# A change to a kernel

A Trainium2 kernel in Tile for eight cores. Each change is traced through the code before it is run; then its result is given, and at the end why.

## The inputs

From the reference program:

~~~python
D_MODEL = 1024
BATCH = 1
SEQ = 512
DEPTH = 1
N_HEADS_A = 8
HEAD_DIM = 64
N_KV_GROUPS = 2
Q_PER_GROUP = N_HEADS_A // N_KV_GROUPS
D_ATTN = N_HEADS_A * HEAD_DIM
D_KV = N_KV_GROUPS * HEAD_DIM
CMP_BLOCK = 32
CMP_STRIDE = 16
CMP_HIDDEN = 256
SLC_BLOCK = 64
N_SELECT = 16
N_LOCAL = 2
WINDOW = 512
Q_CHUNK = 128
ATTN_SCALE = HEAD_DIM ** -0.5
NEG = -1e30
FORCE_SCORE = 1e4
D_RNN = D_MODEL
N_RNN_BLOCKS = 16
RNN_BLOCK = D_RNN // N_RNN_BLOCKS
CONV_WIDTH = 4
LRU_C = 8.0
D_FF = 4 * D_MODEL
EPS = 1e-6
IN_SIZES = (D_ATTN, D_KV, D_KV, D_KV, D_KV, D_KV, D_KV, N_HEADS_A * 3, D_RNN, D_RNN, D_MODEL, D_MODEL)
IN_SPLITS = tuple(int(v) for v in np.cumsum(IN_SIZES)[:-1])
D_IN = int(sum(IN_SIZES))
kernel_name = "hybrid_nsa_rglru_gated_block"
~~~

The reference program's inputs, by name, type and shape, before any split over the cores:

~~~text
x: bfloat16 [1, 512, 1024]
norm1_w: bfloat16 [1, 1024]
w_in: bfloat16 [1, 1024, 5400]
cmp_pos_k: bfloat16 [1, 32, 64]
cmp_pos_v: bfloat16 [1, 32, 64]
cmp_k_w1: bfloat16 [1, 2048, 256]
cmp_k_w2: bfloat16 [1, 256, 64]
cmp_v_w1: bfloat16 [1, 2048, 256]
cmp_v_w2: bfloat16 [1, 256, 64]
conv_w: bfloat16 [1, 4, 1024]
conv_b: bfloat16 [1, 1024]
lru_w_a: bfloat16 [1, 16, 64, 64]
lru_b_a: bfloat16 [1, 1024]
lru_w_i: bfloat16 [1, 16, 64, 64]
lru_b_i: bfloat16 [1, 1024]
lru_lambda: bfloat16 [1, 1024]
w_up_attn: bfloat16 [1, 512, 1024]
w_up_rnn: bfloat16 [1, 1024, 1024]
w_out: bfloat16 [1, 1024, 1024]
norm2_w: bfloat16 [1, 1024]
mlp_w1: bfloat16 [1, 1024, 4096]
mlp_w2: bfloat16 [1, 4096, 1024]
final_norm_w: bfloat16 [1024]
~~~

## The kernel

This version passes the check below.

~~~python
import concourse.bass as bass
import concourse.tile as tile
from concourse import mybir
ALL = ("core_a", "core_b", "hbm")
BF = mybir.dt.bfloat16
F32 = mybir.dt.float32
AF = mybir.ActivationFunctionType
OP = mybir.AluOpType
AX = mybir.AxisListType
NEG = -1e30
EPS = 1e-6
GROUPS = [list(range(8))]
def input_shard_spec():
    return {
        "conv_w": (None, None, ALL),
        "conv_b": (None, ALL),
        "lru_w_a": (None, ALL, None, None),
        "lru_b_a": (None, ALL),
        "lru_w_i": (None, ALL, None, None),
        "lru_b_i": (None, ALL),
        "lru_lambda": (None, ALL),
        "cmp_k_w1": (None, None, ("core_b", "hbm")),
        "cmp_v_w1": (None, None, ("core_b", "hbm")),
        "w_up_attn": (None, None, ALL),
        "w_up_rnn": (None, None, ALL),
        "mlp_w1": (None, None, ALL),
        "mlp_w2": (None, ALL, None),
    }
def kernel(tc, ins, outs):
    nc = tc.nc
    x, out = ins["x"][0], outs[0][0]
    w_in = ins["w_in"][0]
    pid = nc.sync.partition_id()
    grp = pid // 4
    ET = mybir.EngineType
    ordered = {ET.PE, ET.DVE, ET.Activation, ET.Pool, ET.SP}
    with tc.sbuf_pool(name="sb", bufs=1) as sb, tc.psum_pool(name="ps", bufs=1) as psp, tc.manual_schedule(engines=ordered):
        def T(name, shape, dt=BF, tag=None):
            return sb.tile(shape, dt, name=name, tag=tag or name)
        nbuf = {"z": 3, "s": 3, "o": 2}
        def ps(tag, shape=(128, 512), dt=F32):
            return psp.tile(list(shape), dt, name=tag, tag=tag, bufs=nbuf[tag])
        mm = nc.tensor.matmul
        act = nc.scalar.activation
        vts = nc.vector.tensor_scalar
        vtt = nc.vector.tensor_tensor
        stt = nc.vector.scalar_tensor_tensor
        nc.scalar.preload_act_table_set("natural_log_exp_and_others")
        ident = T("ident", [128, 128])
        nc.gpsimd.memset(ident[:], 1.0)
        nc.gpsimd.affine_select(ident[:], ident[:], pattern=[[-1, 128]], compare_op=OP.is_equal, fill=0.0, base=0, channel_multiplier=1)
        powc = T("powc", [128, 1], F32)
        nc.vector.memset(powc[:], -0.5)
        xt = T("xt", [128, 4, 1024], tag="B")
        for i in range(4):
            nc.sync.dma_start(out=xt[:, i, :], in_=x[i * 128:(i + 1) * 128, :])
        vecs = T("vecs", [24, 128])
        for i, t in enumerate((ins["norm1_w"][0], ins["norm2_w"][0], ins["final_norm_w"][:])):
            nc.scalar.dma_start(out=vecs[8 * i:8 * i + 8, :], in_=t.rearrange("(a b) -> a b", b=128))
        vecb = T("vecb", [32, 136])
        nc.gpsimd.dma_start(out=vecb[0:4, 0:128], in_=ins["conv_w"][0])
        for i, k in enumerate(("conv_b", "lru_b_a", "lru_b_i", "lru_lambda")):
            nc.gpsimd.dma_start(out=vecb[4 + i:5 + i, 0:128], in_=ins[k][:, :])
        pos = T("pos", [32, 128])
        nc.gpsimd.dma_start(out=pos[:, 0:64], in_=ins["cmp_pos_k"][0])
        nc.gpsimd.dma_start(out=pos[:, 64:128], in_=ins["cmp_pos_v"][0])
        def wload(dst, col, n):
            nc.sync.dma_start(out=dst, in_=w_in[:, bass.ds(col, n)].rearrange("(j p) c -> p j c", p=128))
        wqk = T("wqk", [128, 8, 2, 64])
        wload(wqk[:, :, 1, :], pid * 128 - grp * 448 + 768, 64)
        wload(wqk[:, :, 0, :], pid * 64, 64)
        wxr = T("wxr", [128, 8, 128])
        wload(wxr[:], pid * 128 + 1304, 128)
        wc = T("wc", [128, 8, 2, 64])
        wload(wc[:, :, 0, :], grp * 64 + 512, 64)
        wload(wc[:, :, 1, :], grp * 64 + 640, 64)
        wgr = T("wgr", [128, 8, 128])
        wload(wgr[:], pid * 128 + 2328, 128)
        cw1 = T("cw1", [128, 32, 64])
        wg3 = T("wg3", [128, 8, 3])
        wga = T("wga", [128, 8, 128])
        wgb = T("wgb", [128, 8, 128])
        xo = T("xo", [64, 1024])
        wua = T("wua", [128, 8, 128])
        wua_src = ins["w_up_attn"][0].rearrange("(h d) c -> d h c", d=64)
        wur = T("wur", [128, 8, 128])
        wo = T("wo", [128, 8, 1024])
        w1 = T("w1", [128, 8, 512])
        w2 = T("w2", [128, 4, 1024])
        def gate(dst, src):
            nc.vector.tensor_copy(dst, src)
        cw2k = T("cw2k", [128, 4, 128])
        cw2v = T("cw2v", [128, 4, 64])
        wa = T("wa", [128, 128])
        wi = T("wi", [128, 128])
        nc.vector.memset(wa[:], 0.0)
        nc.vector.memset(wi[:], 0.0)
        nc.vector.memset(cw2k[:], 0.0)
        nc.vector.memset(cw2v[:], 0.0)
        for t, k in ((wa, "lru_w_a"), (wi, "lru_w_i")):
            nc.gpsimd.dma_start(out=t[0:64, 0:64], in_=ins[k][0, 0])
            nc.gpsimd.dma_start(out=t[64:128, 64:128], in_=ins[k][0, 1])
        nc.gpsimd.dma_start(out=cw2k[0:64, :, 0:64], in_=ins["cmp_k_w2"][0].rearrange("(j p) c -> p j c", p=64))
        nc.gpsimd.dma_start(out=cw2v[64:128, :, :], in_=ins["cmp_v_w2"][0].rearrange("(j p) c -> p j c", p=64))
        onesd = T("onesd", [128, 128])
        nc.vector.memset(onesd[:], 1.0 / 1024.0)
        g4 = (nc.vector.partition_id() // 4) * 4
        xr = T("xr", [128, 515])
        nc.vector.memset(xr[:, 0:3], 0.0)
        hg = T("hg", [128, 32])
        nc.vector.memset(hg[:], 0.0)
        kcT = T("kcT", [128, 128])
        nc.vector.memset(kcT[:, 32:128], 0.0)
        vecp = ps("s", [128, 24], BF)
        nc.tensor.transpose(vecp[:], vecs[:], ident[0:24, 0:24])
        vec = T("vec", [128, 24], F32)
        nc.vector.tensor_copy(vec[:], vecp[:])
        n1w, n2w, fw = vec[:, 0:8], vec[:, 8:16], vec[:, 16:24]
        junk = T("junk", [128, 1024], tag="gel")
        ssq = T("ssq", [128, 4], F32)
        rstd = T("rstd", [128, 4], F32)
        xnT = T("xnT", [128, 8, 512])
        for h in range(2):
            for i in (2 * h, 2 * h + 1):
                act(junk[:], xt[:, i, :], AF.Square, accum_out=ssq[:, i:i + 1])
            for j2 in range(4):
                tp = ps("z" if j2 % 2 else "s", [128, 2, 256], BF)
                for e in range(2):
                    for i in range(2):
                        j = 2 * j2 + e
                        nc.tensor.transpose(tp[:, e, i * 128:(i + 1) * 128], xt[:, 2 * h + i, j * 128:(j + 1) * 128], ident[:])
                for e in range(2):
                    j = 2 * j2 + e
                    d = xnT[:, j, 256 * h:256 * h + 256]
                    if e == 1 and h == 1 and j2 == 3:
                        act(d, tp[:, e, :], AF.Copy, scale=n1w[:, j:j + 1])
                    else:
                        nc.vector.tensor_scalar_mul(d, tp[:, e, :], n1w[:, j:j + 1])
        msq = T("msq", [128, 4], F32)
        vts(msq[:], ssq[:], 1.0 / 1024.0, EPS, op0=OP.mult, op1=OP.add)
        nc.gpsimd.tensor_tensor(rstd[:], msq[:], powc[:, 0:1].to_broadcast([128, 4]), op=OP.pow)
        rhi, rlo = T("rhi", [128, 4]), T("rlo", [128, 4])
        nc.vector.tensor_copy(rhi[:], rstd[:])
        vtt(rlo[:], rstd[:], rhi[:], op=OP.subtract)
        rb = T("rb", [128, 512], F32)
        def row_broadcast():
            rbp = ps("s")
            for i in range(4):
                for n, r in enumerate((rhi, rlo)):
                    mm(rbp[:, 128 * i:128 * i + 128], lhsT=r[:, i:i + 1].to_broadcast([128, 128]), rhs=ident[:], start=(n == 0), stop=(n == 1))
            nc.scalar.copy(rb[:], rbp[:])
        def proj(lhs, tag="z"):
            p = ps(tag)
            for j in range(8):
                mm(p[:], lhsT=lhs(j), rhs=xnT[:, j, :], start=(j == 0), stop=(j == 7))
            return p
        def exchange(dst, src, **pattern):
            with tc.collective(replica_groups=GROUPS, shared_outs=[dst], sems=1) as cc:
                (recv,) = cc.sems
                inc = cc.remote_dma_broadcast_einops(dst, src, remote_sem=recv, **pattern)
                cc.wait_inc(recv, inc, acquire=[dst])
        GATHER = dict(repeat="R p f -> S p R f")
        SCATTER = dict(rearrange="R p S f -> S p R f")
        def gelu_x2(dst, xin, sq, inner, th):
            act(sq, xin, AF.Square)
            vts(sq, sq, 0.044715, 1.0, op0=OP.mult, op1=OP.add)
            vtt(inner, xin, sq, op=OP.mult)
            r = act(th, inner, AF.Tanh, scale=0.7978845608028654)
            stt(dst, in0=th, scalar=1.0, in1=xin, op0=OP.add, op1=OP.mult)
            return r
        qkp = ps("z")
        for h in range(2):
            for j in range(8):
                mm(qkp[:, 256 * h:256 * h + 256], lhsT=wqk[:, j, :, :], rhs=xnT[:, j, 256 * h:256 * h + 256], start=(j == 0), stop=(j == 7))
        row_broadcast()
        qT = T("qT", [128, 512])
        vtt(qT[:], qkp[:], rb[:], op=OP.mult)
        kvA = T("kvA", [64, 8, 512], tag="D")
        exchange(kvA[:], qT[64:128, :], **GATHER)
        gate(cw1[:, 0, 0:1], qT[:, 0:1])
        for lo, k in ((0, "cmp_k_w1"), (64, "cmp_v_w1")):
            nc.sync.dma_start(out=cw1[lo:lo + 64, :, :], in_=ins[k][0].rearrange("(a d) h -> d a h", d=64))
        wload(wg3[:], pid * 3 + 1280, 3)
        wload(wga[:], pid * 128 + 3352, 128)
        wload(wgb[:], pid * 128 + 4376, 128)
        vecq = ps("s", [128, 64], BF)
        nc.tensor.transpose(vecq[:, 0:8], vecb[0:8, 0:128], ident[0:8, 0:8])
        nc.tensor.transpose(vecq[:, 32:64], pos[:], ident[0:32, 0:32])
        xrp = proj(lambda j: wxr[:, j, :])
        vecc = T("vecc", [128, 8], F32)
        nc.vector.tensor_copy(vecc[:], vecq[:, 0:8])
        posT = T("posT", [128, 32])
        nc.vector.tensor_copy(posT[:], vecq[:, 32:64])
        cvw, cvb, ba, bi, lam = vecc[:, 0:4], vecc[:, 4:5], vecc[:, 5:6], vecc[:, 6:7], vecc[:, 7:8]
        cvd = T("cvd", [128, 4, 128])
        vtt(cvd[:], ident[:].unsqueeze(1).to_broadcast([128, 4, 128]), cvw.unsqueeze(2).to_broadcast([128, 4, 128]), op=OP.mult)
        sp8 = T("sp8", [128, 6], F32)
        nc.vector.tensor_scalar_mul(sp8[:, 0:1], lam, -1.0)
        vtt(sp8[:, 1:2], lam, sp8[:, 0:1], op=OP.min)
        act(sp8[:, 2:3], sp8[:, 1:2], AF.Exp)
        act(sp8[:, 3:4], sp8[:, 2:3], AF.Ln, bias=1.0)
        nc.scalar.preload_act_table_set("exp_and_others")
        vtt(xr[:, 3:515], xrp[:], rb[:], op=OP.mult)
        stt(sp8[:, 4:5], in0=sp8[:, 0:1], scalar=0.0, in1=sp8[:, 3:4], op0=OP.max, op1=OP.add)
        nc.vector.tensor_scalar_mul(sp8[:, 5:6], sp8[:, 4:5], -4.0)
        nc.vector.tensor_scalar_mul(sp8[:, 4:5], sp8[:, 4:5], 4.0)
        cpos, cneg = sp8[:, 4:5], sp8[:, 5:6]
        hb = T("hb", [128, 2], F32)
        nc.vector.tensor_scalar_mul(hb[:, 0:1], ba, 0.5)
        nc.vector.tensor_scalar_mul(hb[:, 1:2], bi, 0.5)
        cp = proj(lambda j: wc[:, j, :, :])
        xcp = ps("z")
        for i in range(4):
            mm(xcp[:], lhsT=cvd[:, i, :], rhs=xr[:, i:i + 512], start=(i == 0), stop=(i == 3))
        kcvc = T("kcvc", [128, 512])
        vtt(kcvc[:], cp[:], rb[:], op=OP.mult)
        xcb = T("xcb", [128, 512])
        act(xcb[:], xcp[:], AF.Identity, bias=cvb)
        kb = T("kb", [128, 31, 32])
        for hf in range(2):
            vtt(kb[:, :, hf * 16:hf * 16 + 16],
                kcvc[:, hf * 16:hf * 16 + 496].rearrange("p (n s) -> p n s", s=16),
                posT[:, hf * 16:hf * 16 + 16].unsqueeze(1).to_broadcast([128, 31, 16]), op=OP.add)
        mk = T("mk", [128, 128])
        nc.gpsimd.memset(mk[:], 0.0)
        nc.gpsimd.affine_select(mk[:], mk[:], pattern=[[-1, 128]], compare_op=OP.is_ge, fill=NEG, base=0, channel_multiplier=1)
        mt = T("mt", [128, 128])
        nc.gpsimd.memset(mt[:], 0.0)
        nc.gpsimd.affine_select(mt[:], mt[:], pattern=[[1, 128]], compare_op=OP.is_ge, fill=NEG, base=0, channel_multiplier=-1)
        kT = [T("ks", [128, 512]), T("kw", [128, 512])]
        vaug = T("vaug", [128, 4, 2, 65])
        hgl = T("hgl", [128, 4, 128])
        vcaug = T("vcaug", [128, 65])
        nc.gpsimd.memset(kT[0][64:128, :], 0.0)
        nc.gpsimd.memset(kT[1][64:128, :], 0.0)
        nc.gpsimd.memset(vaug[:, :, :, 64:65], 1.0)
        nc.gpsimd.memset(hgl[:], 0.0)
        nc.gpsimd.memset(vcaug[:, 64:65], 1.0)
        mtc = T("mtc", [128, 512])
        nc.gpsimd.memset(mtc[:], 0.0)
        nc.gpsimd.affine_select(mtc[:], mtc[:], pattern=[[1, 512]], compare_op=OP.is_ge, fill=NEG, base=-31, channel_multiplier=-16)
        mkc = T("mkc", [128, 4, 31])
        nc.gpsimd.memset(mkc[:], 0.0)
        nc.gpsimd.affine_select(mkc[:], mkc[:], pattern=[[128, 4], [-16, 31]], compare_op=OP.is_ge, fill=NEG, base=-31, channel_multiplier=1)
        grp_ = proj(lambda j: wgr[:, j, :])
        rp, ip = ps("z"), ps("z")
        mm(rp[:], lhsT=wa[:], rhs=xcb[:], start=True, stop=True)
        mm(ip[:], lhsT=wi[:], rhs=xcb[:], start=True, stop=True)
        tr, ti_ = T("tr", [128, 512], F32), T("ti", [128, 512], F32)
        u, av, bv = T("u", [128, 512], F32), T("av", [128, 512], F32), T("bv", [128, 512], F32)
        act(tr[:], rp[:], AF.Tanh, scale=0.5, bias=hb[:, 0:1])
        act(av[:], tr[:], AF.Exp, scale=cneg, bias=cneg)
        act(u[:], tr[:], AF.Tanh, scale=cpos, bias=cpos)
        act(ti_[:], ip[:], AF.Tanh, scale=0.5, bias=hb[:, 1:2])
        gr, g1, g2, g3 = (T(n, [128, 512], F32, tag=n) for n in ("gr", "g1", "g2", "g3"))
        gel = T("gel", [128, 512], F32)
        vtt(gr[:], grp_[:], rb[:], op=OP.mult)
        for a in range(2):
            nc.vector.tensor_copy(kT[a][0:64, :], kvA[:, bass.ds(g4 + 2 * a, 1), :].squeeze(1))
        vd = T("vd", [128, 512])
        for a in range(2):
            nc.vector.tensor_copy(vd[64 * a:64 * a + 64, :], kvA[:, bass.ds(g4 + 2 * a + 1, 1), :].squeeze(1))
        for lo in (0, 64):
            nc.sync.dma_start(out=wua[lo:lo + 64, :, :], in_=wua_src)
        nc.sync.dma_start(out=wur[:], in_=ins["w_up_rnn"][0].rearrange("(j p) c -> p j c", p=128))
        for c in range(2):
            nc.sync.dma_start(out=xo[32 * c:32 * c + 32, :], in_=x[bass.ds(pid * 32 + 256 * c, 32), :])
        negm = T("negm", [128, 3, 4])
        scm = T("scm", [128, 4, 31], F32)
        acc = T("acc", [128, 4, 64], F32)
        att = T("att", [128, 4, 64])
        attT = [T("attT0", [128, 128]), T("attT1", [128, 128])]
        den = T("den", [128, 2, 3, 2], F32)
        def row_max(a, qi):
            nk = 128 * (qi + 1)
            sp = ps("s")
            mm(sp[:, 0:nk], lhsT=qT[:, qi * 128:(qi + 1) * 128], rhs=kT[a][:, 0:nk], start=True, stop=False)
            mm(sp[:, nk - 128:nk], lhsT=ident[:], rhs=mk[:], start=False, stop=True)
            nc.vector.tensor_reduce(negm[:, a, qi:qi + 1], sp[:, 0:nk], axis=AX.X, op=OP.max, negate=True)
        def minus_max(dst, a, q0, q1, stop):
            for qi in range(q0 // 128, q1 // 128):
                o = qi * 128 - q0
                mm(dst[:, o:o + 128], lhsT=negm[:, a, qi:qi + 1].to_broadcast([128, 128]), rhs=ident[:], start=False, stop=stop and o + q0 + 128 == q1)
        hk, hv = ps("o", [128, 31]), ps("o", [128, 31])
        for a in range(32):
            for t, lo in ((hk, 0), (hv, 64)):
                mm(t[lo:lo + 64, :], lhsT=cw1[lo:lo + 64, a, :], rhs=kb[lo:lo + 64, :, a], start=(a == 0), stop=(a == 31), tile_position=(lo, lo))
        hx = T("hx", [128, 31], F32)
        nc.vector.tensor_copy(hx[0:64, :], hk[0:64, :])
        nc.vector.tensor_copy(hx[64:128, :], hv[64:128, :])
        hsq, hin, hth = (T(n, [128, 31], F32) for n in ("hsq", "hin", "hth"))
        gelu_x2(hg[:, 0:31], hx[:], hsq[:], hin[:], hth[:])
        hgA = T("hgA", [128, 8, 32])
        exchange(hgA[:], hg[:], **GATHER)
        vtp = ps("s", [128, 4, 128], BF)
        for i in range(4):
            nc.tensor.transpose(vtp[:, i, :], vd[:, 128 * i:128 * i + 128], ident[:])
        act(bv[:], av[:], AF.Square)
        nc.scalar.copy(vaug[:, :, :, 0:64], vtp[:].rearrange("p i (a d) -> p i a d", a=2))
        act(g1[:], gr[:], AF.Square)
        nc.scalar.preload_act_table_set("sqrt_and_others")
        for a in range(2):
            row_max(a, 0)
        stt(u[:], in0=bv[:], scalar=1.0, in1=u[:], op0=OP.add, op1=OP.mult)
        act(bv[:], u[:], AF.Sqrt, scale=0.25)
        nc.scalar.preload_act_table_set("exp_and_others")
        stt(ti_[:], in0=ti_[:], scalar=1.0, in1=xcb[:], op0=OP.add, op1=OP.mult)
        for a in range(2):
            row_max(a, 1)
        vts(g1[:], g1[:], 0.044715, 1.0, op0=OP.mult, op1=OP.add)
        vtt(g2[:], gr[:], g1[:], op=OP.mult)
        act(g3[:], g2[:], AF.Tanh, scale=0.7978845608028654)
        vtt(bv[:], bv[:], ti_[:], op=OP.mult)
        hs = T("hs", [128, 512], F32)
        rnT = [T("rnT0", [128, 256]), T("rnT1", [128, 256])]
        attA = [T(f"attA{c}", [128, 8, 128]) for c in range(2)]
        rnA = [T(f"rnA{c}", [128, 8, 256]) for c in range(2)]
        for c in range(2):
            sl = slice(256 * c, 256 * c + 256)
            nc.vector.tensor_tensor_scan(hs[:, sl], av[:, sl], bv[:, sl], 0.0 if c == 0 else hs[:, 255:256], op0=OP.mult, op1=OP.add)
            stt(gel[:, sl], in0=g3[:, sl], scalar=1.0, in1=gr[:, sl], op0=OP.add, op1=OP.mult)
            stt(rnT[c][:], in0=hs[:, sl], scalar=0.5, in1=gel[:, sl], op0=OP.mult, op1=OP.mult)
        exchange(rnA[0][:], rnT[0][:], **GATHER)
        exchange(rnA[1][:], rnT[1][:], **GATHER)
        gas, gbs = T("gas", [128, 512], F32), T("gbs", [128, 512], F32)
        gp = ps("s", [128, 4, 4])
        for i in range(4):
            for j in range(8):
                mm(gp[:, i, 0:3], lhsT=xnT[:, j, i * 128:(i + 1) * 128], rhs=wg3[:, j, :], start=(j == 0), stop=(j == 7))
        gt = T("gt", [128, 4, 3], F32)
        gates = T("gates", [128, 4, 3], F32)
        vtt(gt[:], gp[:, :, 0:3], rstd[:].unsqueeze(2).to_broadcast([128, 4, 3]), op=OP.mult)
        act(gt[:], gt[:], AF.Tanh, scale=0.5)
        vts(gates[:], gt[:], 0.5, 0.5, op0=OP.mult, op1=OP.add)
        gap = proj(lambda j: wga[:, j, :])
        nc.vector.tensor_copy(hgl[:, :, 0:32], hgA[:, bass.ds(g4, 4), :])
        gate(wo[:, 0, 0:1], hgl[:, 0, 0:1])
        for q in range(4):
            nc.sync.dma_start(out=wo[:, 2 * q:2 * q + 2, :], in_=ins["w_out"][0, 256 * q:256 * q + 256, :].rearrange("(j p) c -> p j c", p=128))
        kcp = ps("o", [128, 32])
        for i in range(4):
            mm(kcp[:], lhsT=cw2k[:, i, :], rhs=hgl[:, i, 0:32], start=(i == 0), stop=(i == 3))
        nc.vector.tensor_scalar_mul(kcT[:, 0:32], kcp[:], 0.5)
        vcp = ps("o", [128, 64])
        for i in range(4):
            mm(vcp[:], lhsT=hgl[:, i, :], rhs=cw2v[:, i, :], start=(i == 0), stop=(i == 3))
        nc.vector.tensor_scalar_mul(vcaug[:, 0:64], vcp[:], 0.5)
        def row_max_cmp():
            scp = ps("s", [128, 4, 32])
            for qi in range(4):
                mm(scp[:, qi, 0:31], lhsT=qT[:, qi * 128:(qi + 1) * 128], rhs=kcT[:, 0:31], start=True, stop=True)
            vtt(scm[:], scp[:, :, 0:31], mkc[:], op=OP.add)
            nc.vector.tensor_reduce(negm[:, 2, :], scm[:], axis=AX.X, op=OP.max, negate=True)
            nc.vector.tensor_scalar_min(negm[:, 2, :], negm[:, 2, :], 1e29)
        pT = {}
        def scores(c):
            q0, q1 = 256 * c, 256 * c + 256
            for a in range(2):
                for k0 in range(0, 2 * c + 2, 2):
                    st = ps("s")
                    p = T(f"pT{a}{c}{k0}", [128, 512])
                    off = 0
                    for kbi in (k0, k0 + 1):
                        lo = max(q0, kbi * 128)
                        n = q1 - lo
                        dg = kbi * 128 >= q0
                        mm(st[:, off:off + n], lhsT=kT[a][:, kbi * 128:kbi * 128 + 128], rhs=qT[:, lo:q1], start=True, stop=False)
                        if dg:
                            mm(st[:, off:off + 128], lhsT=ident[:], rhs=mt[:], start=False, stop=False)
                        minus_max(st[:, off:off + n], a, lo, q1, True)
                        pT[a, c, kbi] = (p, off, lo)
                        off += n
                    act(p[:, 0:off], st[:, 0:off], AF.Exp, scale=0.125)
        def scores_cmp(c):
            q0, q1 = 256 * c, 256 * c + 256
            stc = ps("s", [128, 256])
            mm(stc[:], lhsT=kcT[:], rhs=qT[:, q0:q1], start=True, stop=False)
            mm(stc[:], lhsT=ident[:], rhs=mtc[:, q0:q1], start=False, stop=False)
            minus_max(stc, 2, q0, q1, True)
            pTc = T(f"pTc{c}", [128, 256])
            act(pTc[:], stc[:], AF.Exp, scale=0.125)
            return pTc
        def values(c, o):
            for a in range(2):
                for i in range(2):
                    qi = 2 * c + i
                    for kbi in range(qi + 1):
                        p, off, lo = pT[a, c, kbi]
                        b = off + qi * 128 - lo
                        mm(o[:, a, i, :], lhsT=p[:, b:b + 128], rhs=vaug[:, kbi, a, :], start=(kbi == 0), stop=(kbi == qi))
        def values_cmp(c, o, pTc):
            for i in range(2):
                mm(o[:, 2, i, :], lhsT=pTc[:, i * 128:(i + 1) * 128], rhs=vcaug[:], start=True, stop=True)
        def combine(c, o):
            nc.vector.tensor_scalar_max(den[:, c], o[:, :, :, 64], 1e-20)
            nc.vector.reciprocal(den[:, c], den[:, c])
            for a, g in ((0, 1), (1, 2), (2, 0)):
                vtt(den[:, c, a, :], den[:, c, a, :], gates[:, 2 * c:2 * c + 2, g], op=OP.mult)
            for i in range(2):
                act(acc[:, 2 * c + i, :], o[:, 0, i, 0:64], AF.Copy, scale=den[:, c, 0, i:i + 1])
            for i in range(2):
                qi = 2 * c + i
                stt(acc[:, qi, :], in0=o[:, 1, i, 0:64], scalar=den[:, c, 1, i:i + 1], in1=acc[:, qi, :], op0=OP.mult, op1=OP.add)
            for i in range(2):
                qi = 2 * c + i
                stt(att[:, qi, :], in0=o[:, 2, i, 0:64], scalar=den[:, c, 2, i:i + 1], in1=acc[:, qi, :], op0=OP.mult, op1=OP.add)
        def transposed(c):
            atp = ps("s", [128, 128], BF)
            nc.tensor.transpose(atp[:], att[:, 2 * c:2 * c + 2, :], ident[:])
            nc.vector.tensor_copy(attT[c][:], atp[:])
            exchange(attA[c][:], attT[c][:], **GATHER)
        o0, o1 = ps("o", [128, 3, 2, 65]), ps("o", [128, 3, 2, 65])
        scores(0)
        row_max_cmp()
        values(0, o0)
        pTc = scores_cmp(0)
        for a in range(2):
            row_max(a, 2)
        values_cmp(0, o0, pTc)
        combine(0, o0)
        vtt(gas[:], gap[:], rb[:], op=OP.mult)
        act(gas[:], gas[:], AF.Tanh, scale=0.5)
        for a in range(2):
            row_max(a, 3)
        transposed(0)
        gbp = proj(lambda j: wgb[:, j, :])
        scores(1)
        pTc = scores_cmp(1)
        values(1, o1)
        values_cmp(1, o1, pTc)
        combine(1, o1)
        transposed(1)
        vtt(gbs[:], gbp[:], rb[:], op=OP.mult)
        act(gbs[:], gbs[:], AF.Tanh, scale=0.5)
        gate(w1[:, 0, 0:1], attA[0][:, 0, 0:1])
        for q in range(2):
            nc.sync.dma_start(out=w1[:, 4 * q:4 * q + 4, :], in_=ins["mlp_w1"][0, 512 * q:512 * q + 512, :].rearrange("(j p) c -> p j c", p=128))
        for q in range(2):
            nc.sync.dma_start(out=w2[:, 2 * q:2 * q + 2, :], in_=ins["mlp_w2"][0, 256 * q:256 * q + 256, :].rearrange("(j p) c -> p j c", p=128))
        xop = ps("s", [128, 8, 64], BF)
        for j in range(8):
            nc.tensor.transpose(xop[:, j, :], xo[:, j * 128:(j + 1) * 128], ident[0:64, 0:64])
        xoT = T("xoT", [128, 8, 64], F32)
        nc.scalar.copy(xoT[:], xop[:])
        m1, m2 = T("m1", [128, 512], F32, tag="g1"), T("m2", [128, 512], F32, tag="g2")
        mg, mgA = [T(f"mg{c}", [128, 8, 32]) for c in range(2)], [T(f"mgA{c}", [128, 8, 32]) for c in range(2)]
        x2b, x2 = [T(f"x2b{c}", [128, 256]) for c in range(2)], [T(f"x2{c}", [128, 8, 32], F32) for c in range(2)]
        x2A = [T(f"x2A{c}", [128, 8, 256]) for c in range(2)]
        r2 = T("r2", [128, 2, 32], F32)
        def up(c):
            t0 = 256 * c
            upr = ps("z", [128, 256])
            for j in range(8):
                mm(upr[:], lhsT=wur[:, j, :], rhs=rnA[c][:, j, :], start=(j == 0), stop=(j == 7))
            ups = [ps("z", [128, 128]), ps("z", [128, 128])]
            for h in range(8):
                for b in range(2):
                    mm(ups[b][:], lhsT=wua[64 * b:64 * b + 64, h, :], rhs=attA[c][64 * b:64 * b + 64, h, :], start=(h == 0), stop=(h == 7))
            stt(m2[:, t0:t0 + 256], in0=gbs[:, t0:t0 + 256], scalar=1.0, in1=upr[:], op0=OP.add, op1=OP.mult)
            for b in range(2):
                s = slice(t0 + 128 * b, t0 + 128 * b + 128)
                stt(m1[:, s], in0=gas[:, s], scalar=1.0, in1=ups[b][:], op0=OP.add, op1=OP.mult)
            vtt(mg[c][:].rearrange("p s t -> p (s t)"), m1[:, t0:t0 + 256], m2[:, t0:t0 + 256], op=OP.add)
            exchange(mgA[c][:], mg[c][:], **SCATTER)
        def resid(c):
            x2p = ps("o", [128, 8, 32])
            for d in range(8):
                for j in range(8):
                    mm(x2p[:, d, :], lhsT=wo[:, j, d * 128:(d + 1) * 128], rhs=mgA[c][:, j, :], start=(j == 0), stop=(j == 7))
            stt(x2b[c][:].rearrange("p (d t) -> p d t", t=32), in0=x2p[:], scalar=0.5, in1=xoT[:, :, 32 * c:32 * c + 32], op0=OP.mult, op1=OP.add)
            exchange(x2A[c][:], x2b[c][:], **GATHER)
            stt(x2[c][:], in0=x2p[:], scalar=0.5, in1=xoT[:, :, 32 * c:32 * c + 32], op0=OP.mult, op1=OP.add)
            sq2 = T(f"sq2{c}", [128, 8, 32])
            act(sq2[:], x2[c][:], AF.Square)
            msp = ps("o", [128, 32])
            for d in range(8):
                mm(msp[:], lhsT=onesd[:], rhs=sq2[:, d, :], start=(d == 0), stop=(d == 7))
            nc.vector.tensor_scalar_add(r2[:, c, :], msp[:], EPS)
            nc.vector.reciprocal(r2[:, c, :], r2[:, c, :])
        yA = [T(f"yA{c}", [128, 8, 256]) for c in range(2)]
        def mlp(c, between):
            x2v = x2A[c][:].rearrange("p r (d t) -> p d r t", t=32)
            h2 = []
            for i2 in range(2):
                hp = ps("z", [128, 2, 256])
                for i in range(2):
                    for j in range(8):
                        mm(hp[:, i, :], lhsT=w1[:, j, (2 * i2 + i) * 128:(2 * i2 + i + 1) * 128], rhs=x2v[:, j], start=(j == 0), stop=(j == 7))
                rl = T(f"rl{i2}{c}", [128, 512], F32, tag=("tr", "u")[i2])
                nc.vector.tensor_scalar_max(rl[:], hp[:].rearrange("p a b -> p (a b)"), 0.0)
                h2.append(T(f"h2{i2}{c}", [128, 2, 256]))
                act(h2[i2][:].rearrange("p a b -> p (a b)"), rl[:], AF.Square)
            between()
            yin = T(f"yin{c}", [128, 8, 256], tag="D" if c else "B")
            for d2 in range(4):
                yp = ps("s", [128, 2, 256])
                for e in range(2):
                    d = 2 * d2 + e
                    for i in range(4):
                        mm(yp[:, e, :], lhsT=w2[:, i, d * 128:(d + 1) * 128], rhs=h2[i // 2][:, i % 2, :], start=(i == 0), stop=(i == 3))
                src = yp[:].rearrange("p e (s t) -> p s e t", t=32)
                dst = yin[:].rearrange("p s (d t) -> p s d t", t=32)[:, :, 2 * d2:2 * d2 + 2, :]
                if d2 % 2 == 0:
                    nc.vector.tensor_copy(dst, src)
                else:
                    nc.scalar.copy(dst, src)
            exchange(yA[c][:], yin[:], **SCATTER)
        oA = T("oA", [128, 2, 8, 256], tag="xnT")
        def final(c):
            ysp = ps("o", [128, 8, 32])
            for r in range(8):
                mm(ysp[:].rearrange("p d t -> p (d t)"), lhsT=ident[:], rhs=yA[c][:, r, :], start=(r == 0), stop=(r == 7))
            x3, y3 = T(f"x3{c}", [128, 8, 32]), T(f"y3{c}", [128, 8, 32], F32)
            vtt(y3[:], ysp[:], r2[:, c, :].unsqueeze(1).to_broadcast([128, 8, 32]), op=OP.mult)
            vtt(x3[:], y3[:], x2[c][:], op=OP.add)
            sq3 = T(f"sq3{c}", [128, 8, 4, 32], tag=("ti", "av")[c])
            act(sq3[:], x3[:].unsqueeze(2).to_broadcast([128, 8, 4, 32]), AF.Square)
            opp = ps("o", [128, 2, 128])
            for d in range(8):
                j = d // 2
                mm(opp[32 * j:32 * j + 32, d % 2, :], lhsT=x3[:, d, :], rhs=dfw[:, d, :], start=True, stop=True, tile_position=(0, 32 * j))
            stp = ps("s", [128, 1])
            for d in range(8):
                mm(stp[:], lhsT=sq3[:, d, :, :], rhs=onesd[:, 0:1], start=(d == 0), stop=(d == 7))
            s3 = T(f"s3{c}", [128, 2], F32)
            nc.vector.tensor_scalar_add(s3[:, 0:1], stp[:], EPS)
            nc.gpsimd.tensor_tensor(s3[:, 1:2], s3[:, 0:1], powc[:, 0:1], op=OP.pow)
            ob = T(f"ob{c}", [128, 256])
            nc.vector.tensor_scalar_mul(ob[:], opp[:].rearrange("p a b -> p (a b)"), s3[:, 1:2])
            exchange(oA[:, c], ob[:], **GATHER)
            dst = out[256 * c:256 * c + 256, :].rearrange("(r t) (j f) -> j t r f", t=32, f=256)
            for j in range(4):
                nc.sync.dma_start(out=dst[j], in_=oA[32 * j:32 * j + 32, c])
        dfw = T("dfw", [128, 8, 128], tag="gel")
        for d in range(8):
            nc.gpsimd.tensor_scalar_mul(dfw[:, d, :], ident[:], fw[:, d:d + 1])
        up(0)
        up(1)
        for j in range(8):
            nc.vector.tensor_scalar_mul(w1[:, j, :], w1[:, j, :], n2w[:, j:j + 1])
        resid(0)
        resid(1)
        mlp(0, lambda: None)
        mlp(1, lambda: final(0))
        final(1)
~~~

## The check

Each version is built for the chip and then run in the instruction-level simulator with its race detector on. The run must end, and the outputs must be finite and agree with the reference within bounds. A version can fail by a data race, a semaphore race, a deadlock, NaN or inf, wrong values, a read of memory that it has not written, or a refusal by the build. The simulator fills memory that was never written with NaN and refuses most reads of bytes that still belong to an earlier tile. Tile gives a tile its slot at its first write; tiles of one tag take their slots in the order in which the code first writes them, while other ready work may be reordered; a deadlock over slots is found when the kernel is built.

## Change 1, to the kernel above

~~~diff
--- before.py
+++ after.py
@@ -51,11 +51,15 @@
         nc.gpsimd.affine_select(ident[:], ident[:], pattern=[[-1, 128]], compare_op=OP.is_equal, fill=0.0, base=0, channel_multiplier=1)
         powc = T("powc", [128, 1], F32)
         nc.vector.memset(powc[:], -0.5)
+        tiny = T("tiny", [128, 1], F32)
+        nc.vector.memset(tiny[:], 1e-36)
         xt = T("xt", [128, 4, 1024], tag="B")
         for i in range(4):
             nc.sync.dma_start(out=xt[:, i, :], in_=x[i * 128:(i + 1) * 128, :])
-        vecs = T("vecs", [24, 128])
-        for i, t in enumerate((ins["norm1_w"][0], ins["norm2_w"][0], ins["final_norm_w"][:])):
+        vecn = T("vecn", [8, 128])
+        nc.scalar.dma_start(out=vecn[:], in_=ins["norm1_w"][0].rearrange("(a b) -> a b", b=128))
+        vecs = T("vecs", [16, 128])
+        for i, t in enumerate((ins["norm2_w"][0], ins["final_norm_w"][:])):
             nc.scalar.dma_start(out=vecs[8 * i:8 * i + 8, :], in_=t.rearrange("(a b) -> a b", b=128))
         vecb = T("vecb", [32, 136])
         nc.gpsimd.dma_start(out=vecb[0:4, 0:128], in_=ins["conv_w"][0])
@@ -76,8 +80,9 @@
         wload(wc[:, :, 1, :], grp * 64 + 640, 64)
         wgr = T("wgr", [128, 8, 128])
         wload(wgr[:], pid * 128 + 2328, 128)
+        wg3 = T("wg3", [128, 8, 3])
+        wload(wg3[:], pid * 3 + 1280, 3)
         cw1 = T("cw1", [128, 32, 64])
-        wg3 = T("wg3", [128, 8, 3])
         wga = T("wga", [128, 8, 128])
         wgb = T("wgb", [128, 8, 128])
         xo = T("xo", [64, 1024])
@@ -111,14 +116,16 @@
         nc.vector.memset(hg[:], 0.0)
         kcT = T("kcT", [128, 128])
         nc.vector.memset(kcT[:, 32:128], 0.0)
-        vecp = ps("s", [128, 24], BF)
-        nc.tensor.transpose(vecp[:], vecs[:], ident[0:24, 0:24])
+        vecp = ps("o", [128, 24], BF)
+        nc.tensor.transpose(vecp[:, 0:8], vecn[:], ident[0:8, 0:8])
         vec = T("vec", [128, 24], F32)
-        nc.vector.tensor_copy(vec[:], vecp[:])
+        nc.vector.tensor_copy(vec[:, 0:8], vecp[:, 0:8])
         n1w, n2w, fw = vec[:, 0:8], vec[:, 8:16], vec[:, 16:24]
         junk = T("junk", [128, 1024], tag="gel")
         ssq = T("ssq", [128, 4], F32)
+        msq = T("msq", [128, 4], F32)
         rstd = T("rstd", [128, 4], F32)
+        rhi, rlo = T("rhi", [128, 4]), T("rlo", [128, 4])
         xnT = T("xnT", [128, 8, 512])
         for h in range(2):
             for i in (2 * h, 2 * h + 1):
@@ -132,14 +139,13 @@
                 for e in range(2):
                     j = 2 * j2 + e
                     d = xnT[:, j, 256 * h:256 * h + 256]
-                    if e == 1 and h == 1 and j2 == 3:
+                    if e == 1 and h == 1 and j2 >= 2:
                         act(d, tp[:, e, :], AF.Copy, scale=n1w[:, j:j + 1])
                     else:
                         nc.vector.tensor_scalar_mul(d, tp[:, e, :], n1w[:, j:j + 1])
-        msq = T("msq", [128, 4], F32)
-        vts(msq[:], ssq[:], 1.0 / 1024.0, EPS, op0=OP.mult, op1=OP.add)
-        nc.gpsimd.tensor_tensor(rstd[:], msq[:], powc[:, 0:1].to_broadcast([128, 4]), op=OP.pow)
-        rhi, rlo = T("rhi", [128, 4]), T("rlo", [128, 4])
+                if h == 1 and j2 == 1:
+                    vts(msq[:], ssq[:], 1.0 / 1024.0, EPS, op0=OP.mult, op1=OP.add)
+                    nc.gpsimd.tensor_tensor(rstd[:], msq[:], powc[:, 0:1].to_broadcast([128, 4]), op=OP.pow)
         nc.vector.tensor_copy(rhi[:], rstd[:])
         vtt(rlo[:], rstd[:], rhi[:], op=OP.subtract)
         rb = T("rb", [128, 512], F32)
@@ -172,7 +178,27 @@
         for h in range(2):
             for j in range(8):
                 mm(qkp[:, 256 * h:256 * h + 256], lhsT=wqk[:, j, :, :], rhs=xnT[:, j, 256 * h:256 * h + 256], start=(j == 0), stop=(j == 7))
+            if h == 0:
+                vecq = ps("s", [128, 80], BF)
+                nc.tensor.transpose(vecq[:, 0:8], vecb[0:8, 0:128], ident[0:8, 0:8])
+                nc.tensor.transpose(vecq[:, 32:64], pos[:], ident[0:32, 0:32])
+                nc.tensor.transpose(vecq[:, 64:80], vecs[:], ident[0:16, 0:16])
         row_broadcast()
+        vecc = T("vecc", [128, 8], F32)
+        nc.vector.tensor_copy(vecc[:], vecq[:, 0:8])
+        posT = T("posT", [128, 32])
+        nc.vector.tensor_copy(posT[:], vecq[:, 32:64])
+        nc.vector.tensor_copy(vec[:, 8:24], vecq[:, 64:80])
+        cvw, cvb, ba, bi, lam = vecc[:, 0:4], vecc[:, 4:5], vecc[:, 5:6], vecc[:, 6:7], vecc[:, 7:8]
+        sp8 = T("sp8", [128, 6], F32)
+        nc.vector.tensor_scalar_mul(sp8[:, 0:1], lam, -1.0)
+        vtt(sp8[:, 1:2], lam, sp8[:, 0:1], op=OP.min)
+        act(sp8[:, 2:3], sp8[:, 1:2], AF.Exp)
+        act(sp8[:, 3:4], sp8[:, 2:3], AF.Ln, bias=1.0)
+        nc.scalar.preload_act_table_set("exp_and_others")
+        cvd = T("cvd", [128, 4, 128])
+        for i in range(4):
+            nc.gpsimd.tensor_scalar_mul(cvd[:, i, :], ident[:], cvw[:, i:i + 1])
         qT = T("qT", [128, 512])
         vtt(qT[:], qkp[:], rb[:], op=OP.mult)
         kvA = T("kvA", [64, 8, 512], tag="D")
@@ -180,27 +206,9 @@
         gate(cw1[:, 0, 0:1], qT[:, 0:1])
         for lo, k in ((0, "cmp_k_w1"), (64, "cmp_v_w1")):
             nc.sync.dma_start(out=cw1[lo:lo + 64, :, :], in_=ins[k][0].rearrange("(a d) h -> d a h", d=64))
-        wload(wg3[:], pid * 3 + 1280, 3)
         wload(wga[:], pid * 128 + 3352, 128)
         wload(wgb[:], pid * 128 + 4376, 128)
-        vecq = ps("s", [128, 64], BF)
-        nc.tensor.transpose(vecq[:, 0:8], vecb[0:8, 0:128], ident[0:8, 0:8])
-        nc.tensor.transpose(vecq[:, 32:64], pos[:], ident[0:32, 0:32])
         xrp = proj(lambda j: wxr[:, j, :])
-        vecc = T("vecc", [128, 8], F32)
-        nc.vector.tensor_copy(vecc[:], vecq[:, 0:8])
-        posT = T("posT", [128, 32])
-        nc.vector.tensor_copy(posT[:], vecq[:, 32:64])
-        cvw, cvb, ba, bi, lam = vecc[:, 0:4], vecc[:, 4:5], vecc[:, 5:6], vecc[:, 6:7], vecc[:, 7:8]
-        cvd = T("cvd", [128, 4, 128])
-        vtt(cvd[:], ident[:].unsqueeze(1).to_broadcast([128, 4, 128]), cvw.unsqueeze(2).to_broadcast([128, 4, 128]), op=OP.mult)
-        sp8 = T("sp8", [128, 6], F32)
-        nc.vector.tensor_scalar_mul(sp8[:, 0:1], lam, -1.0)
-        vtt(sp8[:, 1:2], lam, sp8[:, 0:1], op=OP.min)
-        act(sp8[:, 2:3], sp8[:, 1:2], AF.Exp)
-        act(sp8[:, 3:4], sp8[:, 2:3], AF.Ln, bias=1.0)
-        nc.scalar.preload_act_table_set("exp_and_others")
-        vtt(xr[:, 3:515], xrp[:], rb[:], op=OP.mult)
         stt(sp8[:, 4:5], in0=sp8[:, 0:1], scalar=0.0, in1=sp8[:, 3:4], op0=OP.max, op1=OP.add)
         nc.vector.tensor_scalar_mul(sp8[:, 5:6], sp8[:, 4:5], -4.0)
         nc.vector.tensor_scalar_mul(sp8[:, 4:5], sp8[:, 4:5], 4.0)
@@ -208,6 +216,7 @@
         hb = T("hb", [128, 2], F32)
         nc.vector.tensor_scalar_mul(hb[:, 0:1], ba, 0.5)
         nc.vector.tensor_scalar_mul(hb[:, 1:2], bi, 0.5)
+        vtt(xr[:, 3:515], xrp[:], rb[:], op=OP.mult)
         cp = proj(lambda j: wc[:, j, :, :])
         xcp = ps("z")
         for i in range(4):
@@ -216,23 +225,18 @@
         vtt(kcvc[:], cp[:], rb[:], op=OP.mult)
         xcb = T("xcb", [128, 512])
         act(xcb[:], xcp[:], AF.Identity, bias=cvb)
-        kb = T("kb", [128, 31, 32])
-        for hf in range(2):
-            vtt(kb[:, :, hf * 16:hf * 16 + 16],
-                kcvc[:, hf * 16:hf * 16 + 496].rearrange("p (n s) -> p n s", s=16),
-                posT[:, hf * 16:hf * 16 + 16].unsqueeze(1).to_broadcast([128, 31, 16]), op=OP.add)
+        kT = [T("ks", [128, 512]), T("kw", [128, 512])]
+        vaug = T("vaug", [128, 4, 2, 65])
+        hgl = T("hgl", [128, 4, 128])
+        vcaug = T("vcaug", [128, 65])
+        nc.gpsimd.memset(kT[0][64:128, :], 0.0)
+        nc.gpsimd.memset(kT[1][64:128, :], 0.0)
         mk = T("mk", [128, 128])
         nc.gpsimd.memset(mk[:], 0.0)
         nc.gpsimd.affine_select(mk[:], mk[:], pattern=[[-1, 128]], compare_op=OP.is_ge, fill=NEG, base=0, channel_multiplier=1)
         mt = T("mt", [128, 128])
         nc.gpsimd.memset(mt[:], 0.0)
         nc.gpsimd.affine_select(mt[:], mt[:], pattern=[[1, 128]], compare_op=OP.is_ge, fill=NEG, base=0, channel_multiplier=-1)
-        kT = [T("ks", [128, 512]), T("kw", [128, 512])]
-        vaug = T("vaug", [128, 4, 2, 65])
-        hgl = T("hgl", [128, 4, 128])
-        vcaug = T("vcaug", [128, 65])
-        nc.gpsimd.memset(kT[0][64:128, :], 0.0)
-        nc.gpsimd.memset(kT[1][64:128, :], 0.0)
         nc.gpsimd.memset(vaug[:, :, :, 64:65], 1.0)
         nc.gpsimd.memset(hgl[:], 0.0)
         nc.gpsimd.memset(vcaug[:, 64:65], 1.0)
@@ -248,23 +252,27 @@
         mm(ip[:], lhsT=wi[:], rhs=xcb[:], start=True, stop=True)
         tr, ti_ = T("tr", [128, 512], F32), T("ti", [128, 512], F32)
         u, av, bv = T("u", [128, 512], F32), T("av", [128, 512], F32), T("bv", [128, 512], F32)
+        gr, g1, g2, g3 = (T(n, [128, 512], F32, tag=n) for n in ("gr", "g1", "g2", "g3"))
+        gel = T("gel", [128, 512], F32)
+        kb = T("kb", [128, 31, 32])
+        vd = T("vd", [128, 512])
+        def load_kb(hf):
+            vtt(kb[:, :, hf * 16:hf * 16 + 16],
+                kcvc[:, hf * 16:hf * 16 + 496].rearrange("p (n s) -> p n s", s=16),
+                posT[:, hf * 16:hf * 16 + 16].unsqueeze(1).to_broadcast([128, 31, 16]), op=OP.add)
+        for a in range(2):
+            nc.vector.tensor_copy(kT[a][0:64, :], kvA[:, bass.ds(g4 + 2 * a, 1), :].squeeze(1))
+        load_kb(0)
+        load_kb(1)
+        for a in range(2):
+            nc.vector.tensor_copy(vd[64 * a:64 * a + 64, :], kvA[:, bass.ds(g4 + 2 * a + 1, 1), :].squeeze(1))
+        vtt(gr[:], grp_[:], rb[:], op=OP.mult)
         act(tr[:], rp[:], AF.Tanh, scale=0.5, bias=hb[:, 0:1])
         act(av[:], tr[:], AF.Exp, scale=cneg, bias=cneg)
         act(u[:], tr[:], AF.Tanh, scale=cpos, bias=cpos)
+        act(g1[:], gr[:], AF.Square)
+        act(bv[:], av[:], AF.Square)
         act(ti_[:], ip[:], AF.Tanh, scale=0.5, bias=hb[:, 1:2])
-        gr, g1, g2, g3 = (T(n, [128, 512], F32, tag=n) for n in ("gr", "g1", "g2", "g3"))
-        gel = T("gel", [128, 512], F32)
-        vtt(gr[:], grp_[:], rb[:], op=OP.mult)
-        for a in range(2):
-            nc.vector.tensor_copy(kT[a][0:64, :], kvA[:, bass.ds(g4 + 2 * a, 1), :].squeeze(1))
-        vd = T("vd", [128, 512])
-        for a in range(2):
-            nc.vector.tensor_copy(vd[64 * a:64 * a + 64, :], kvA[:, bass.ds(g4 + 2 * a + 1, 1), :].squeeze(1))
-        for lo in (0, 64):
-            nc.sync.dma_start(out=wua[lo:lo + 64, :, :], in_=wua_src)
-        nc.sync.dma_start(out=wur[:], in_=ins["w_up_rnn"][0].rearrange("(j p) c -> p j c", p=128))
-        for c in range(2):
-            nc.sync.dma_start(out=xo[32 * c:32 * c + 32, :], in_=x[bass.ds(pid * 32 + 256 * c, 32), :])
         negm = T("negm", [128, 3, 4])
         scm = T("scm", [128, 4, 31], F32)
         acc = T("acc", [128, 4, 64], F32)
@@ -281,10 +289,24 @@
             for qi in range(q0 // 128, q1 // 128):
                 o = qi * 128 - q0
                 mm(dst[:, o:o + 128], lhsT=negm[:, a, qi:qi + 1].to_broadcast([128, 128]), rhs=ident[:], start=False, stop=stop and o + q0 + 128 == q1)
+        row_max(0, 0)
+        row_max(1, 0)
+        row_max(0, 1)
+        row_max(1, 1)
+        vts(g1[:], g1[:], 0.044715, 1.0, op0=OP.mult, op1=OP.add)
+        vtt(g2[:], gr[:], g1[:], op=OP.mult)
+        act(g3[:], g2[:], AF.Tanh, scale=0.7978845608028654)
         hk, hv = ps("o", [128, 31]), ps("o", [128, 31])
         for a in range(32):
             for t, lo in ((hk, 0), (hv, 64)):
                 mm(t[lo:lo + 64, :], lhsT=cw1[lo:lo + 64, a, :], rhs=kb[lo:lo + 64, :, a], start=(a == 0), stop=(a == 31), tile_position=(lo, lo))
+        vtp = ps("z", [128, 4, 128], BF)
+        for i in range(4):
+            nc.tensor.transpose(vtp[:, i, :], vd[:, 128 * i:128 * i + 128], ident[:])
+        gp = ps("s", [128, 4, 4])
+        for i in range(4):
+            for j in range(8):
+                mm(gp[:, i, 0:3], lhsT=xnT[:, j, i * 128:(i + 1) * 128], rhs=wg3[:, j, :], start=(j == 0), stop=(j == 7))
         hx = T("hx", [128, 31], F32)
         nc.vector.tensor_copy(hx[0:64, :], hk[0:64, :])
         nc.vector.tensor_copy(hx[64:128, :], hv[64:128, :])
@@ -292,24 +314,30 @@
         gelu_x2(hg[:, 0:31], hx[:], hsq[:], hin[:], hth[:])
         hgA = T("hgA", [128, 8, 32])
         exchange(hgA[:], hg[:], **GATHER)
-        vtp = ps("s", [128, 4, 128], BF)
-        for i in range(4):
-            nc.tensor.transpose(vtp[:, i, :], vd[:, 128 * i:128 * i + 128], ident[:])
-        act(bv[:], av[:], AF.Square)
+        gate(wua[:, 0, 0:1], hg[:, 0:1])
+        for lo in (0, 64):
+            nc.sync.dma_start(out=wua[lo:lo + 64, :, :], in_=wua_src)
+        nc.sync.dma_start(out=wur[:], in_=ins["w_up_rnn"][0].rearrange("(j p) c -> p j c", p=128))
+        for c in range(2):
+            nc.sync.dma_start(out=xo[32 * c:32 * c + 32, :], in_=x[bass.ds(pid * 32 + 256 * c, 32), :])
+        def load_wo(q):
+            nc.sync.dma_start(out=wo[:, 2 * q:2 * q + 2, :], in_=ins["w_out"][0, 256 * q:256 * q + 256, :].rearrange("(j p) c -> p j c", p=128))
+        load_wo(0)
+        gt = T("gt", [128, 4, 3], F32)
+        gates = T("gates", [128, 4, 3], F32)
+        vtt(gt[:], gp[:, :, 0:3], rstd[:].unsqueeze(2).to_broadcast([128, 4, 3]), op=OP.mult)
+        act(gt[:], gt[:], AF.Tanh, scale=0.5)
+        nc.scalar.preload_act_table_set("natural_log_exp_and_others")
+        vts(gates[:], gt[:], 0.5, 0.5, op0=OP.mult, op1=OP.add)
+        stt(u[:], in0=bv[:], scalar=1.0, in1=u[:], op0=OP.add, op1=OP.mult)
+        act(bv[:], u[:], AF.Ln, scale=0.25, bias=tiny[:])
+        act(bv[:], bv[:], AF.Exp, scale=0.5)
         nc.scalar.copy(vaug[:, :, :, 0:64], vtp[:].rearrange("p i (a d) -> p i a d", a=2))
-        act(g1[:], gr[:], AF.Square)
-        nc.scalar.preload_act_table_set("sqrt_and_others")
-        for a in range(2):
-            row_max(a, 0)
-        stt(u[:], in0=bv[:], scalar=1.0, in1=u[:], op0=OP.add, op1=OP.mult)
-        act(bv[:], u[:], AF.Sqrt, scale=0.25)
-        nc.scalar.preload_act_table_set("exp_and_others")
         stt(ti_[:], in0=ti_[:], scalar=1.0, in1=xcb[:], op0=OP.add, op1=OP.mult)
-        for a in range(2):
-            row_max(a, 1)
-        vts(g1[:], g1[:], 0.044715, 1.0, op0=OP.mult, op1=OP.add)
-        vtt(g2[:], gr[:], g1[:], op=OP.mult)
-        act(g3[:], g2[:], AF.Tanh, scale=0.7978845608028654)
+        stt(gel[:], in0=g3[:], scalar=1.0, in1=gr[:], op0=OP.add, op1=OP.mult)
+        gas, gbs = T("gas", [128, 512], F32), T("gbs", [128, 512], F32)
+        gap = proj(lambda j: wga[:, j, :])
+        gbp = proj(lambda j: wgb[:, j, :])
         vtt(bv[:], bv[:], ti_[:], op=OP.mult)
         hs = T("hs", [128, 512], F32)
         rnT = [T("rnT0", [128, 256]), T("rnT1", [128, 256])]
@@ -318,33 +346,18 @@
         for c in range(2):
             sl = slice(256 * c, 256 * c + 256)
             nc.vector.tensor_tensor_scan(hs[:, sl], av[:, sl], bv[:, sl], 0.0 if c == 0 else hs[:, 255:256], op0=OP.mult, op1=OP.add)
-            stt(gel[:, sl], in0=g3[:, sl], scalar=1.0, in1=gr[:, sl], op0=OP.add, op1=OP.mult)
             stt(rnT[c][:], in0=hs[:, sl], scalar=0.5, in1=gel[:, sl], op0=OP.mult, op1=OP.mult)
-        exchange(rnA[0][:], rnT[0][:], **GATHER)
-        exchange(rnA[1][:], rnT[1][:], **GATHER)
-        gas, gbs = T("gas", [128, 512], F32), T("gbs", [128, 512], F32)
-        gp = ps("s", [128, 4, 4])
-        for i in range(4):
-            for j in range(8):
-                mm(gp[:, i, 0:3], lhsT=xnT[:, j, i * 128:(i + 1) * 128], rhs=wg3[:, j, :], start=(j == 0), stop=(j == 7))
-        gt = T("gt", [128, 4, 3], F32)
-        gates = T("gates", [128, 4, 3], F32)
-        vtt(gt[:], gp[:, :, 0:3], rstd[:].unsqueeze(2).to_broadcast([128, 4, 3]), op=OP.mult)
-        act(gt[:], gt[:], AF.Tanh, scale=0.5)
-        vts(gates[:], gt[:], 0.5, 0.5, op0=OP.mult, op1=OP.add)
-        gap = proj(lambda j: wga[:, j, :])
+            exchange(rnA[c][:], rnT[c][:], **GATHER)
         nc.vector.tensor_copy(hgl[:, :, 0:32], hgA[:, bass.ds(g4, 4), :])
-        gate(wo[:, 0, 0:1], hgl[:, 0, 0:1])
-        for q in range(4):
-            nc.sync.dma_start(out=wo[:, 2 * q:2 * q + 2, :], in_=ins["w_out"][0, 256 * q:256 * q + 256, :].rearrange("(j p) c -> p j c", p=128))
         kcp = ps("o", [128, 32])
-        for i in range(4):
-            mm(kcp[:], lhsT=cw2k[:, i, :], rhs=hgl[:, i, 0:32], start=(i == 0), stop=(i == 3))
-        nc.vector.tensor_scalar_mul(kcT[:, 0:32], kcp[:], 0.5)
         vcp = ps("o", [128, 64])
-        for i in range(4):
-            mm(vcp[:], lhsT=hgl[:, i, :], rhs=cw2v[:, i, :], start=(i == 0), stop=(i == 3))
-        nc.vector.tensor_scalar_mul(vcaug[:, 0:64], vcp[:], 0.5)
+        def compressed():
+            for i in range(4):
+                mm(kcp[:], lhsT=cw2k[:, i, :], rhs=hgl[:, i, 0:32], start=(i == 0), stop=(i == 3))
+            nc.vector.tensor_scalar_mul(kcT[:, 0:32], kcp[:], 0.5)
+            for i in range(4):
+                mm(vcp[:], lhsT=hgl[:, i, :], rhs=cw2v[:, i, :], start=(i == 0), stop=(i == 3))
+            nc.vector.tensor_scalar_mul(vcaug[:, 0:64], vcp[:], 0.5)
         def row_max_cmp():
             scp = ps("s", [128, 4, 32])
             for qi in range(4):
@@ -409,34 +422,38 @@
             nc.tensor.transpose(atp[:], att[:, 2 * c:2 * c + 2, :], ident[:])
             nc.vector.tensor_copy(attT[c][:], atp[:])
             exchange(attA[c][:], attT[c][:], **GATHER)
-        o0, o1 = ps("o", [128, 3, 2, 65]), ps("o", [128, 3, 2, 65])
         scores(0)
+        compressed()
         row_max_cmp()
+        for a in range(2):
+            row_max(a, 2)
+        o0 = ps("o", [128, 3, 2, 65])
         values(0, o0)
         pTc = scores_cmp(0)
         for a in range(2):
-            row_max(a, 2)
+            row_max(a, 3)
         values_cmp(0, o0, pTc)
+        pTc = scores_cmp(1)
         combine(0, o0)
-        vtt(gas[:], gap[:], rb[:], op=OP.mult)
-        act(gas[:], gas[:], AF.Tanh, scale=0.5)
-        for a in range(2):
-            row_max(a, 3)
+        scores(1)
         transposed(0)
-        gbp = proj(lambda j: wgb[:, j, :])
-        scores(1)
-        pTc = scores_cmp(1)
+        o1 = ps("o", [128, 3, 2, 65])
         values(1, o1)
         values_cmp(1, o1, pTc)
         combine(1, o1)
         transposed(1)
-        vtt(gbs[:], gbp[:], rb[:], op=OP.mult)
-        act(gbs[:], gbs[:], AF.Tanh, scale=0.5)
-        gate(w1[:, 0, 0:1], attA[0][:, 0, 0:1])
+        gate(wo[:, 2, 0:1], attT[0][:, 0:1])
+        for q in range(1, 4):
+            load_wo(q)
+        gate(w1[:, 0, 0:1], attA[1][:, 0, 0:1])
         for q in range(2):
             nc.sync.dma_start(out=w1[:, 4 * q:4 * q + 4, :], in_=ins["mlp_w1"][0, 512 * q:512 * q + 512, :].rearrange("(j p) c -> p j c", p=128))
         for q in range(2):
             nc.sync.dma_start(out=w2[:, 2 * q:2 * q + 2, :], in_=ins["mlp_w2"][0, 256 * q:256 * q + 256, :].rearrange("(j p) c -> p j c", p=128))
+        vtt(gas[:], gap[:], rb[:], op=OP.mult)
+        act(gas[:], gas[:], AF.Tanh, scale=0.5)
+        vtt(gbs[:], gbp[:], rb[:], op=OP.mult)
+        act(gbs[:], gbs[:], AF.Tanh, scale=0.5)
         xop = ps("s", [128, 8, 64], BF)
         for j in range(8):
             nc.tensor.transpose(xop[:, j, :], xo[:, j * 128:(j + 1) * 128], ident[0:64, 0:64])
~~~

### Trace

**Step 1. The hunks in order.**
- `tiny` is added. `vecs` splits into `vecn` [8,128] and `vecs` [16,128].
- The `wg3` load moves earlier on the sync queue.
- `vecp` moves from PSUM tag "s" to "o" and fills only `vec[:, 0:8]`.
- `msq` and `rstd` move into the h=1 loop. Two evacuations, not one, go to ScalarE.
- `vecq` grows to 80 columns and sits between the halves of `qkp`.
- The `kT` tiles and memsets, `kb`, `vd`, `gr` and the tanh block are reordered.
- `row_max` 0 and 1 go before the `hk` loop. `vtp` moves to "z"; `gp` moves earlier.
- `wua`, `wur` and `xo` loads go behind a gate on `hg`; `wo` is split into `load_wo(0)` and the rest.
- Sqrt becomes Ln then Exp. `gap` and `gbp` are both projected early.
- `compressed()`, `row_max`, `scores` and `combine` are reordered. The `w1` gate now reads `attA[1]`.

**Step 2. Does every column of `vec` get the right norm?** `vecs` rows 0-7 hold norm2 and rows 8-15 the final norm. `transpose(vecq[:, 64:80], vecs[:], ident[0:16, 0:16])` puts them in columns 64-71 and 72-79. `tensor_copy(vec[:, 8:24], vecq[:, 64:80])` gives 8-15 = norm2 and 16-23 = final. `n2w` and `fw` are read only near the end. `n1w` reads 0:8, written from `vecp[:, 0:8]`. Column 64 of a bf16 tile is byte 128 and all counts (8, 32, 16) are even, so the pairwise word writes of a 2-byte transpose that the Trainium skill's PSUM page describes are aligned. Columns 8-31 of `vecq` are never written and never read.

**Step 3. Is `ssq` complete when `msq` reads it?** At h=1, j2=1, the four `Square` activations have all been issued: i=0,1 in h=0 and i=2,3 at the head of h=1. Those touch only `xt`, `junk` and `ssq` in SBUF and need no "z" or "s" slot. `rhi` reads `rstd` after the pow on GpSimd. No loop.

**Step 4. `cvd` on GpSimd.** `tensor_scalar_mul(cvd[:, i, :], ident[:], cvw[:, i:i + 1])` has SBUF operands only, with an fp32 [128,1] scalar in `vecc`, written just above. Value: ident[p,f]·cvw[p,i], what the removed broadcast product gave. The first `xcp` matmul reads it after. Legal.

**Step 5. Activation tables.** ScalarE order: `rb` copy, Exp, Ln, `preload exp_and_others`, tanh work, `gt` Tanh, `preload natural_log_exp_and_others`, Ln, Exp, scores Exp, and later `gas` Tanh. Does that give garbage? The Trainium skill's ScalarE page says that a back-end pass puts a load before each activation needing one. A preload is then only a hint; the cost is time.

**Step 6. Ln in place of Sqrt.** `u` = tanh(cpos·(tr+1)) with tr ≥ -1 and cpos > 0, so u ≥ 0; after the stt, u ≥ 0 still. Ln(0.25u + 1e-36): at u = 0 this is about -82.9, and Exp of half is about 1e-18. 1e-36 is a normal fp32, so there is no infinity. Otherwise exp(0.5·ln y) = sqrt(y). Operands: `tiny` is written by the memset near the top. `bv` holds av² when the stt reads it (the Square is issued before), then Ln overwrites it, and `vtt(bv, bv, ti_)` follows the Exp. Data order holds.

**Step 7. Slots of "z" (3).** After the four transposes, first writes run: qkp, xrp, cp, xcp, grp_, rp, ip, vtp, gap, gbp, then upr, ups.
- grp_, rp and ip need xrp, cp and xcp freed by `xr`, `kcvc` and `xcb`, all earlier on their queues.
- vtp needs one of grp_, rp, ip. `gr`, `tr` and `ti_` come before the hx work and do not wait on vtp.
- gap and gbp need the others free: `tr` and `ti_` do it.
- gap and gbp stay held until `gas` and `gbs`. Is a "z" tile requested between? `scores`, `row_max` and `atp` use "s", values use "o". The next is `upr`, which takes vtp's slot, freed by the `vaug` copy; `ups` take gap's and gbp's after the two vtt.
Those vtt sit behind `gate(w1, attA[1])`, which waits on the exchange of `attT[1]`, which needs no "z". No cycle.

**Step 8. Slots of "s" (3) and "o" (2).** "s": vecq, rbp, four row_max tiles, gp, two st, scp, and so on. gp is freed by `vtt(gt...)`, which on VectorE waits on hx, gelu and the `hg` gate; hx needs `hk`, issued on PE before gp. PE then needs no "s" until `scores(0)`. Closed. "o": vecp, hk, hv, kcp, vcp, o0, o1. hv reuses vecp's slot, freed by the first vec copy. kcp and vcp need hk and hv freed by the hx copies. o0 is written in `values(0, o0)`, after `compressed()` reads kcp, so its slot is free. o1 needs vcp freed by the `vcaug` write. Closed.

**Step 9. Attention order.** `scores(0)` uses negm for qi 0 and 1, produced by the four early calls. `row_max_cmp` comes after `kcT`. `scores(1)` needs qi 2 and 3: `row_max(a, 2)` and `row_max(a, 3)` both precede it. Does the rebinding of `pTc` hurt? `values_cmp(0, o0, pTc)` runs before `pTc = scores_cmp(1)`. `scores(1)` sits before `transposed(0)` on PE; its Exps on ScalarE follow `combine(0)`'s Copies, which wait only on `o0` and `den`. No mutual wait.

**Step 10. Gates and loads.** `gate(wua[:, 0, 0:1], hg[:, 0:1])` is overwritten by both 64-row loads. `load_wo(0)` covers j = 0,1; the gate touches j = 2, covered by q = 1; q = 1..3 cover 2-7. On the sync queue, the wait for `hg` stands behind cw1, which `hg` needs and which is issued earlier. wga and wgb are ahead too. Tile tracks these write-after-write pairs.

**Step 11. Other moved reads.** `load_kb` reads `kcvc` and `posT`, written before; its index pattern is unchanged. `vd` and `kT` wait on `kvA`. `gel` shares a tag with `junk`, whose last use is long past, and with `dfw`, written after `rnT` is read. The full-width `gel` covers both halves. The exchange order stays kvA, hg, rnA0, rnA1, attA0, attA1 on all cores. The inside of `tc.collective` is not printed.

**Step 12. PSUM groups.** `vecq` lies in another bank than the open-ended halves of `qkp`, and the first half has stopped. `gp` groups run one after another. `o0` gets its compressed columns after the other groups end. No `first_mm` cuts an open group.

**Step 13. Weighing.** No fault was found. The riskiest access is the pair gap/gbp holding two "z" slots across attention; `vtt(gas[:], gap[:], ...)` and `vtt(gbs[:], gbp[:], ...)`, ahead of `up(0)`, close it. The next is Ln at zero, closed by `bias=tiny[:]`. The forecast is a pass, with residual doubt in builder waits around the exchanges.

Verdict before the run: it passes the check (chance of passing: 84 in 100).

### Result

The version passed the check.

## Why change 1 passed

A near version produced NaN or inf:

~~~text
concourse.bass_interp.WorkerFailure: Worker process crashed during simulation: 1 (exit code 1), 2 (exit code 1), 3 (exit code 1), 4 (exit code 1), 5 (exit code 1), 6 (exit code 1), 7 (exit code 1), 8 (exit code 1)
Worker 1 raised bass_rust.NonfiniteError: dt.float32@u_389_set:[[512, 128], [1, 512]]_acted has 1023 nonfinite elements, 1.56097412109375%
(The other workers' errors are in this exception's `raised`, and on stderr.)
~~~

From that version to this one:

~~~diff
--- before.py
+++ after.py
@@ -52,4 +52,6 @@
         powc = T("powc", [128, 1], F32)
         nc.vector.memset(powc[:], -0.5)
+        tiny = T("tiny", [128, 1], F32)
+        nc.vector.memset(tiny[:], 1e-36)
         xt = T("xt", [128, 4, 1024], tag="B")
         for i in range(4):
@@ -329,5 +331,5 @@
         vts(gates[:], gt[:], 0.5, 0.5, op0=OP.mult, op1=OP.add)
         stt(u[:], in0=bv[:], scalar=1.0, in1=u[:], op0=OP.add, op1=OP.mult)
-        act(bv[:], u[:], AF.Ln, scale=0.25)
+        act(bv[:], u[:], AF.Ln, scale=0.25, bias=tiny[:])
         act(bv[:], bv[:], AF.Exp, scale=0.5)
         nc.scalar.copy(vaug[:, :, :, 0:64], vtp[:].rearrange("p i (a d) -> p i a d", a=2))
~~~

What the near run broke on is the replacement of `Sqrt` by `Ln` and `Exp`. By the code, `u` holds tanh(cpos·(tr+1))·(1 + av²), and nothing keeps it above zero: it is exactly zero where fp32 or the tanh table rounds it there. `Sqrt` of zero is harmless, but the logarithm of zero is not finite.

`act(bv[:], u[:], AF.Ln, scale=0.25, bias=tiny[:])` keeps it right. The Trainium skill's ScalarE page states that the engine applies scale and bias before the function, so zero becomes 1e-36. Its logarithm is about -82.9, and the following `Exp` with `scale=0.5` gives about 1e-18. Against an ordinary `u` the bias rounds away.

The near version differs only by the missing `bias=tiny[:]`, the tile and its memset. Its message names an activation on `u` of shape [128, 512] with 1023 nonfinite elements out of 65,536, or 1.561%. The values are not printed, but the cure bounds them: a NaN, or a `u` below -4e-36, would still fail after 0.25·u + 1e-36, and the logarithm of an ordinary positive value is finite. So those elements are zero, or nearer to zero than fp32 rounding of an ordinary `u` can tell. The `tiny` tile is written by `nc.vector.memset(tiny[:], 1e-36)` near the top, well before its read.

Slot use also holds: `gap` and `gbp` keep two "z" slots until `gas` and `gbs`, and no "z" tile is first written between.

The trace in hindsight. Step 6 decided it: it took u = 0, added 1e-36, and found finite values. The figures recount: ln(1e-36) is -82.9, and Exp of half is 1e-18. No step's conclusion is false. Step 6's `cpos > 0` is stricter than the code secures, since `Ln` of 1 plus a very small exponential can round to zero in fp32; `cpos` of zero or more is enough for its u ≥ 0. Step 7's "four transposes" are four "z" tiles of four transposes each. Step 11 ties `dfw` to the read of `rnT`; what frees the slot is the last read of `gel`, in the `stt` that writes `rnT[1]`. Step 13 ranked the "z" slots above `Ln` at zero; the near run shows that `Ln` at zero is the risk that actually occurs. The slot counts of steps 7 and 8 recount correctly, and the build raised no deadlock. Step 5's "A preload is then only a hint" leaned on how the builder treats preloads, which is not printed; the pass shows no fault in the simulator, and nothing about the chip. Step 11's exchange order can be read from the printed calls; what was left open was how `cc.wait_inc` waits. By default it only declares a count and holds no engine, and this core's later uses of the acquired `dst` wait for it; the pass agrees with that.

To carry over. When a square root is rewritten as `Ln` then `Exp`, check whether the operand can be exactly zero, and look for a small normal fp32 bias inside the `Ln` and a write of that bias before its read.
